# A change to a kernel

A Trainium2 kernel in Tile for eight cores. Each change is traced through the code before it is run; then its result is given, and at the end why.

## The inputs

From the reference program:

~~~python
D_MODEL = 1024
BATCH = 1
SEQ = 1024
DEPTH = 2
N_MIXERS = 2
RMS_EPS = 1e-6
LN_EPS = 1e-5
GMLP_EXPAND = 2
GMLP_WIDTH = GMLP_EXPAND * D_MODEL
GMLP_CHUNK = 128
GMLP_GROUPS = 8
GMLP_GROUP_WIDTH = GMLP_WIDTH // GMLP_GROUPS
HEAD_DIM = 64
HEADS_PER_GROUP = D_MODEL // HEAD_DIM
DILATED_GROUPS = ((128, 1), (512, 4), (2048, 16))
N_DIL_GROUPS = len(DILATED_GROUPS)
ATTN_WIDTH = HEADS_PER_GROUP * HEAD_DIM
ATTN_BLOCK = 128
ROPE_THETA = 10000.0
N_A_LAYERS = (DEPTH + 1) // 2
N_B_LAYERS = DEPTH // 2
kernel_name = "hybrid_gmlp_dilated_attn_trunk"
_drawn_inputs = setup_float32
def setup_float32(seed: int = 0) -> dict:
    key = jax.random.key(0)
    ks = jax.random.split(key, 12)
    D = D_MODEL
    x = jax.random.normal(ks[0], (BATCH, SEQ, D), jnp.float32)
    norm_pre = 1.0 + 0.05 * jax.random.normal(ks[1], (DEPTH, D), jnp.float32)
    norm_post = 1.0 + 0.05 * jax.random.normal(ks[2], (DEPTH, D), jnp.float32)
    a_w_in = jax.random.normal(ks[3], (N_A_LAYERS, D, 3 * GMLP_WIDTH), jnp.float32) * D ** -0.5
    a_ln_g = 1.0 + 0.05 * jax.random.normal(ks[4], (N_A_LAYERS, GMLP_WIDTH), jnp.float32)
    a_ln_b = 0.02 * jax.random.normal(ks[5], (N_A_LAYERS, GMLP_WIDTH), jnp.float32)
    a_w_s = jax.random.normal(ks[6], (N_A_LAYERS, GMLP_GROUPS, GMLP_CHUNK, GMLP_CHUNK), jnp.float32) * GMLP_CHUNK ** -0.5
    a_b_s = 1.0 + 0.1 * jax.random.normal(ks[7], (N_A_LAYERS, GMLP_GROUPS, GMLP_CHUNK), jnp.float32)
    a_w_out = jax.random.normal(ks[8], (N_A_LAYERS, GMLP_WIDTH, D), jnp.float32) * GMLP_WIDTH ** -0.5
    b_w_in = jax.random.normal(ks[9], (N_B_LAYERS, D, N_DIL_GROUPS * 3 * ATTN_WIDTH + ATTN_WIDTH), jnp.float32) * D ** -0.5
    b_w_out = jax.random.normal(ks[10], (N_B_LAYERS, ATTN_WIDTH, D), jnp.float32) * ATTN_WIDTH ** -0.5
    return {"x": x, "norm_pre": norm_pre, "norm_post": norm_post,
            "a_w_in": a_w_in, "a_ln_g": a_ln_g, "a_ln_b": a_ln_b, "a_w_s": a_w_s,
            "a_b_s": a_b_s, "a_w_out": a_w_out, "b_w_in": b_w_in, "b_w_out": b_w_out}
def setup_float32(seed=0):
    import zlib
    import numpy as np
    out = dict(_drawn_inputs(seed))
    spreads = {}
    factors = {'a_ln_b': 5.168}
    for name, (base, spread) in spreads.items():
        noise = np.random.default_rng([zlib.crc32(name.encode()), seed]).standard_normal(out[name].shape)
        drawn = base * np.exp(spread * noise) if base else spread * noise
        out[name] = __import__('jax').numpy.asarray(drawn.astype(out[name].dtype))
    for name, factor in factors.items():
        out[name] = (out[name] * factor).astype(out[name].dtype)
    return out
def setup_inputs():
    return {k: jnp.asarray(v).astype(jnp.bfloat16) for k, v in setup_float32(0).items()}
~~~

## The kernel

This version passes the check below.

~~~python
import numpy as np
import ml_dtypes
import concourse.bass as bass
from concourse import mybir
from concourse.replica_groups import get_cc_xor_peer_info
BF = mybir.dt.bfloat16
F32 = mybir.dt.float32
I32 = mybir.dt.int32
AF = mybir.ActivationFunctionType
OP = mybir.AluOpType
GROUPS = [list(range(8))]
D = 1024
S = 1024
BIG = 1e30
NEGINF = -3e38
LANES = 3
def input_shard_spec():
    m = ("core_a", "core_b", "hbm")
    return {
        "a_ln_g": (None, m),
        "a_ln_b": (None, m),
        "a_w_s": (None, m, None, None),
        "a_b_s": (None, m, None),
    }
def _tables():
    bf = ml_dtypes.bfloat16
    inv = (1.0 / (np.float32(10000.0) ** (np.arange(0, 64, 2, dtype=np.float32) / np.float32(64)))).astype(np.float32)
    ang = np.arange(S, dtype=np.float32)[:, None] * inv[None, :]
    cos = np.tile(np.cos(ang).T, (4, 1))
    sin = np.tile(np.sin(ang).T, (4, 1))
    rot = np.zeros((128, 128), np.float32)
    for h in range(2):
        for i in range(32):
            rot[h * 64 + 32 + i, h * 64 + i] = -1.0
            rot[h * 64 + i, h * 64 + 32 + i] = 1.0
    i = np.arange(128)[:, None]
    j = np.arange(128)[None, :]
    add = lambda ok: np.where(ok, 0.0, -BIG)
    cur, prev = j <= i, j >= i
    res = i % 4 == j % 4
    m01 = np.concatenate([add(prev), add(cur)], 1)
    m2 = np.concatenate([add(res), add(res & cur)], 1)
    small = np.concatenate([np.eye(128, dtype=np.float32), rot], 1).astype(bf)
    big = np.concatenate([cos, sin, m01, m2], 1).astype(bf)
    to_dil = (np.arange(32)[None, :] == i // 4).astype(np.float32)
    to_tok = (np.arange(131)[None, :] - 3 == 4 * (i % 32)).astype(np.float32)
    four = np.arange(4)[None, :]
    small = np.concatenate([small, to_tok.astype(bf)], 1)
    pair = np.concatenate([i % 64 == j % 64, to_dil, i % 4 == four, i // 32 == four, i % 32 == j % 32], 1).astype(np.float32)
    return small, big, pair
def kernel(tc, ins, outs):
    nc = tc.nc
    out = outs[0]
    x = ins["x"]
    PE, ACT, DVE, POOL, SP = nc.tensor, nc.scalar, nc.vector, nc.gpsimd, nc.sync
    small_np, big_np, pair_np = _tables()
    smalld = nc.inline_tensor(small_np, name="ktabs")
    bigd = nc.inline_tensor(big_np, name="ktabb")
    paird = nc.inline_tensor(pair_np, name="ktabp")
    pid = nc.sync.partition_id()
    with tc.sbuf_pool(name="per", bufs=1) as per, tc.sbuf_pool(name="rot2", bufs=2) as r2, tc.psum_pool(name="ps", bufs=1) as psp:
        def bank(shape=(128, 512), dt=F32, tag="ps", nm="bk"):
            return psp.tile(list(shape), dt, name=nm, tag=tag, bufs=6 if tag == "ps" else 2)
        small = per.tile([128, small_np.shape[1]], BF, name="small")
        big = per.tile([128, big_np.shape[1]], BF, name="big")
        ptab = per.tile([128, pair_np.shape[1]], F32, name="ptab")
        pair, to_dil, is_res, is_blk, quad = (ptab[:, a:b] for a, b in ((0, 128), (128, 160), (160, 164), (164, 168), (168, 296)))
        ident, rot, to_tok = small[:, 0:128], small[:, 128:256], small[:, 256:387]
        cos, sin = big[:, 0:1024], big[:, 1024:2048]
        m01, m2 = big[:, 2048:2304], big[:, 2304:2560]
        wout = per.tile([128, 16, D], BF, name="wout")
        bw = per.tile([128, 8, 10, 128], BF, name="bw")
        bwo = per.tile([128, 8, D], BF, name="bwo")
        mhalf = per.tile([128, 8], F32, name="mhalf")
        POOL.memset(mhalf[:], -0.5)
        ones = per.tile([128, 128], BF, name="ones")
        POOL.memset(ones[:], 1.0)
        wide = per.tile([128, 512], BF, name="wide")
        POOL.memset(wide[:], 0.0)
        gP = per.tile([128, 512], BF, name="gP")
        gQ = per.tile([128, 512], BF, name="gQ")
        gF = per.tile([128, 512], BF, name="gF")
        gF4 = per.tile([128, 256], BF, name="gF4")
        x1q = [per.tile([128, 256], F32, name=f"x1q{q}") for q in range(2)]
        xo = [per.tile([128, 512], BF, name=f"xo{h}") for h in range(2)]
        xq = [per.tile([128, 512], BF, name=f"xq{h}") for h in range(2)]
        x1 = [per.tile([128, 512], F32, name=f"x1{h}") for h in range(2)]
        s4 = [per.tile([128, 4], F32, name=f"s4{h}") for h in range(2)]
        h2T = [per.tile([128, 8, 8, 64], BF, name="h2T0"), per.tile([128, 8, 2, 8, 32], BF, name="h2T1")]
        st = per.tile([128, 8, 6], F32, name="st")
        stall = [per.tile([128, 8, 4, 6], F32, name=f"stall{h}") for h in range(2)]
        yR = [per.tile([128, 8, 2, 64], BF, name=f"yR{h}") for h in range(2)]
        h2s = [per.tile([128, 2, 4, 64], BF, name=f"h2s{h}") for h in range(2)]
        def rsqrt(pool, a, n, nm):
            y = pool.tile([128, n], F32, name="rq" + nm)
            POOL.tensor_tensor(y[:], a[:], mhalf[:, 0:n], OP.pow)
            return y
        class Exchange:
            def __init__(self, dst, pieces=1):
                self.dst = dst
                self.cm = tc.collective(replica_groups=GROUPS, shared_outs=[dst], sems=pieces)
                self.cc = self.cm.__enter__()
            def send(self, d_ap, s_ap, **kw):
                inc = self.cc.remote_dma_broadcast_einops(d_ap, s_ap, remote_sem=self.cc.sems[0], **kw)
                self.cc.wait_inc(self.cc.sems[0], inc, acquire=[self.dst])
                self.cm.__exit__(None, None, None)
            def send_pieces(self, d_aps, s_aps, **kw):
                incs = [self.cc.remote_dma_broadcast_einops(d, s, remote_sem=sem, **kw) for d, s, sem in zip(d_aps, s_aps, self.cc.sems)]
                for d, inc, sem in zip(d_aps, incs, self.cc.sems):
                    self.cc.wait_inc(sem, inc, acquire=[d])
                self.cm.__exit__(None, None, None)
        ms_cm = tc.manual_schedule(engines={mybir.EngineType.PE, mybir.EngineType.Activation, mybir.EngineType.DVE, mybir.EngineType.Pool})
        ms_cm.__enter__()
        pa_cm = tc.sbuf_pool(name="pa", bufs=1)
        pa = pa_cm.__enter__()
        pa2_cm = tc.sbuf_pool(name="pa2", bufs=2)
        pa2 = pa2_cm.__enter__()
        xn = pa.tile([128, 8, D], BF, name="xn")
        yA = [pa.tile([128, 8, 2, 64], BF, name=f"yA{h}") for h in range(2)]
        wv = pa.tile([128, 8, 256], BF, name="wv")
        wu = pa.tile([128, 8, 256], BF, name="wu")
        wz = pa.tile([128, 8, 256], BF, name="wz")
        g0 = pa.tile([128, 8], BF, name="g0")
        g0f = pa.tile([128, 8], F32, name="g0f")
        win = ins["a_w_in"]
        loads = []
        def load(dst, src):
            return SP.dma_start(dst, src)
        def big_load(dst, src):
            i = load(dst, src)
            if len(loads) >= LANES:
                tc.add_manual_dep(i.ins, loads[-LANES].ins.name, mybir.DependencyInfo(mybir.DependencyClass.Sync, mybir.DependencyReason.DATA), reason="few loads in flight")
            loads.append(i)
        def loadx(c):
            load(xn[:, c, :], x[0, c * 128:(c + 1) * 128, :])
        def loadw(t, off):
            load(t[:], win[0, :, bass.ds(pid * 256 + off, 256)].rearrange("(k p) n -> p k n", p=128))
        wsn = pa.tile([128, 128], BF, name="wsn")
        lng = pa.tile([128, 2], BF, name="lng")
        lnb = pa.tile([128, 2], BF, name="lnb")
        bsB = pa.tile([128, 128], BF, name="bsB")
        def halves(n):
            return slice(n * 64, n * 64 + 64), slice(n * 512, n * 512 + 512)
        smalls = []
        smalls.append(lambda: load(ptab[:], paird[:, :]))
        for n in range(2):
            ps_, cs = halves(n)
            smalls.append(lambda ps_=ps_, cs=cs: load(xo[0][ps_, :], x[0, bass.ds(pid * 64, 64), cs]))
            smalls.append(lambda ps_=ps_, cs=cs: load(gQ[ps_, :], ins["norm_pre"][1:2, cs].partition_broadcast(64)))
            smalls.append(lambda ps_=ps_, cs=cs: load(gP[ps_, :], ins["norm_post"][0:1, cs].partition_broadcast(64)))
        for n in range(2):
            ps_, cs = halves(n)
            for q in range(2):
                smalls.append(lambda n=n, q=q, cs=cs: load(xo[1][n * 64 + q * 32:n * 64 + q * 32 + 32, :], x[0, bass.ds(pid * 32 + 512 + 256 * q, 32), cs]))
            smalls.append(lambda ps_=ps_, cs=cs: load(gF[ps_, :], ins["norm_post"][1:2, cs].partition_broadcast(64)))
        with nc.allow_non_contiguous_dma(reason="small per-channel vectors"):
            loadx(0)
            load(small[:], smalld[:, :])
            loadx(1)
            load(g0[:], ins["norm_pre"][0, :].rearrange("(k p) -> p k", p=128))
            loadx(2)
            loadw(wv, 2048)
            loadx(3)
            loadx(4)
            loadw(wz, 4096)
            loadx(5)
            loadx(6)
            loadx(7)
            load(wsn[:], ins["a_w_s"][0, 0, :, :])
            load(lng[:], ins["a_ln_g"][0, :].rearrange("(c p) -> p c", p=128))
            load(lnb[:], ins["a_ln_b"][0, :].rearrange("(c p) -> p c", p=128))
            loadw(wu, 0)
            load(bsB[:], ins["a_b_s"][0, 0:1, :].partition_broadcast(128))
        wo3 = ins["a_w_out"][0].rearrange("(k p) n -> p k n", p=128)
        for k in range(16):
            big_load(wout[:, k, :], wo3[:, k, :])
            if k % 2:
                smalls.pop(0)()
        bwin = ins["b_w_in"][0]
        JS = [0, 1, 3, 4, 6, 7, 2, 5, 8, 9]
        for j, src in enumerate(JS):
            for k in range(0, 8, 4):
                big_load(bw[:, k:k + 4, j, :], bwin[k * 128:k * 128 + 512, bass.ds(pid * 128 + src * 1024, 128)].rearrange("(k p) n -> p k n", p=128))
            if smalls:
                smalls.pop(0)()
            if j == 1:
                big_load(big[:, 0:1024], bigd[:, 0:1024])
                big_load(big[:, 1024:2048], bigd[:, 1024:2048])
            if j == 3:
                load(big[:, 2048:2560], bigd[:, 2048:2560])
        while smalls:
            smalls.pop(0)()
        for c in range(4):
            load(gF4[c * 32:c * 32 + 32, :], ins["norm_post"][1:2, c * 256:c * 256 + 256].partition_broadcast(32))
        bo3 = ins["b_w_out"][0].rearrange("(k p) n -> p k n", p=128)
        for k in range(8):
            big_load(bwo[:, k, :], bo3[:, k, :])
        hT = pa.tile([128, 8, S], BF, name="hT")
        vsb = pa.tile([128, 8, 256], BF, name="vsb")
        vh = pa.tile([128, 8, 256], BF, name="vh")
        DVE.tensor_copy(g0f[:], g0[:])
        def fold(t, ks, eng):
            for k in ks:
                if eng is ACT:
                    ACT.activation(t[:, k, :], t[:, k, :], AF.Copy, scale=g0f[:, k:k + 1])
                else:
                    DVE.tensor_scalar(t[:, k, :], t[:, k, :], g0f[:, k:k + 1], None, OP.mult)
        rs_of = {}
        def sq_x(c, eng):
            junk = pa2.tile([128, D], BF, name="junk")
            ss = pa2.tile([128, 1], F32, name="ss", bufs=4)
            rs = pa2.tile([128, 1], F32, name="rs", bufs=4)
            if eng is ACT:
                ACT.activation(junk[:], xn[:, c, :], AF.Square, accum_out=ss[:])
            else:
                DVE.scalar_tensor_tensor(junk[:], xn[:, c, :], 1.0, xn[:, c, :], OP.mult, OP.mult, accum_out=ss[:])
            POOL.tensor_scalar(rs[:], ss[:], 1.0 / D, 1e-6, OP.mult, OP.add)
            POOL.tensor_tensor(rs[:], rs[:], mhalf[:, 0:1], OP.pow)
            rs_of[c] = rs
        tps = {}
        def scale_x(c):
            DVE.tensor_scalar(xn[:, c, :], xn[:, c, :], rs_of[c][:], None, OP.mult)
        def tr_x(c):
            tps[c] = bank((128, 8, 128), BF, nm="tp")
            for k in range(8):
                PE.transpose(tps[c][:, k, :], xn[:, c, k * 128:(k + 1) * 128], ident)
        def evac_x(c, eng):
            (DVE.tensor_copy if eng is DVE else ACT.copy)(hT[:, :, c * 128:(c + 1) * 128], tps[c][:])
        def vpart(c):
            vp = bank((128, 256))
            for k in range(8):
                PE.matmul(vp[:], hT[:, k, c * 128:(c + 1) * 128], wv[:, k, :], start=(k == 0), stop=(k == 7))
            ACT.activation(vsb[:, c, :], vp[:], AF.Gelu)
        def bn(c):
            DVE.bn_stats(st[:, c, :], vsb[:, c, :])
        def stats_send(ex, h):
            ex.send(stall[h][:].rearrange("p r c s -> p r (c s)"), st[:, 4 * h:4 * h + 4, :].rearrange("p c s -> p (c s)"), repeat="R p f -> S p R f")
        def proj_A(w, h, ct, mid=()):
            p = bank()
            for k in range(8):
                if k == 4:
                    for f in mid:
                        f()
                PE.matmul(p[:], w[:, k, ct * 128:(ct + 1) * 128], hT[:, k, h * 512:h * 512 + 512], start=(k == 0), stop=(k == 7))
            return p
        def zpart(h, ct, later=None):
            zp = proj_A(wz, h, ct)
            zt = pa2.tile([128, 512], BF, name="zt")
            ACT.activation(zt[:], zp[:], AF.Tanh, scale=0.5)
            zz = pa2.tile([128, 512], BF, name=f"zz{ct}")
            f = lambda: DVE.scalar_tensor_tensor(zz[:], zt[:], 1.0, zp[:], OP.add, OP.mult)
            f() if later is None else later.append(f)
            return zz
        vn = {}
        def vnorm_stats(h):
            mv = pa2.tile([128, 4, 2], F32, name="mv")
            for c in range(4):
                DVE.bn_aggr(mv[:, c, :], stall[h][:, :, c, :])
            ve = pa2.tile([128, 4], F32, name="ve")
            DVE.tensor_scalar(ve[:], mv[:, :, 1], 1e-5, None, OP.add)
            vn[h] = mv, rsqrt(pa2, ve, 4, "v")
        def vnorm(h):
            mv, rsv = vn[h]
            nmr = pa2.tile([128, 4], F32, name="nmr")
            def one(c):
                DVE.tensor_scalar(vh[:, 4 * h + c, :], vsb[:, 4 * h + c, :], rsv[:, c:c + 1], nmr[:, c:c + 1], OP.mult, OP.add)
            return [lambda: DVE.scalar_tensor_tensor(nmr[:], mv[:, :, 0], -1.0, rsv[:], OP.mult, OP.mult)] + [lambda c=c: one(c) for c in range(4)]
        def spatial(h, ct, zz):
            sp = bank((128, 4, 128))
            for c in range(4):
                PE.matmul(sp[:, c, :], vh[:, 4 * h + c, ct * 128:(ct + 1) * 128], wsT[:], start=True, stop=True)
            sv = pa2.tile([128, 4, 128], BF, name="sv")
            DVE.scalar_tensor_tensor(sv[:], sp[:], hg[:, ct:ct + 1], t2[:, ct:ct + 1, :].to_broadcast([128, 4, 128]), OP.mult, OP.add)
            svz = pa2.tile([128, 512], BF, name=f"svz{ct}")
            DVE.tensor_tensor(svz[:], sv[:].rearrange("p c t -> p (c t)"), zz[:], OP.mult)
            return svz
        ugs = {}
        def upart(h, ct, svz, mid=()):
            up = proj_A(wu, h, ct, mid)
            ug = pa2.tile([128, 512], BF, name="ug")
            ACT.activation(ug[:], up[:], AF.Gelu)
            ugs[h, ct] = ug
            if svz is not None:
                umul(h, ct, svz)
        def umul(h, ct, svz):
            ug = ugs[h, ct]
            if h == 0:
                DVE.tensor_tensor(yA[h][:, :, ct, :], ug[:].rearrange("p (s t) -> p s t", s=8), svz[:].rearrange("p (s t) -> p s t", s=8), OP.mult)
            else:
                a, b = (t[:].rearrange("p (q s t) -> p s q t", q=2, s=8) for t in (ug, svz))
                DVE.tensor_tensor(yA[h][:, :, ct, :].rearrange("p s (q t) -> p s q t", q=2), a, b, OP.mult)
        def out_proj(h, mid=()):
            y2 = bank(tag="oz", nm="y2")
            for kk in range(16):
                if kk == 5:
                    for f in mid:
                        f()
                for n in range(2):
                    PE.matmul(y2[n * 64:n * 64 + 64, :], yR[h][:, kk // 2, kk % 2, :], wout[:, kk, n * 512:(n + 1) * 512], start=(kk == 0), stop=(kk == 15))
            return y2
        def mid_norm(h, mid=(), fill=()):
            y2 = out_proj(h, mid)
            s3 = s4[h]
            yp = r2.tile([128, 512], BF, name="yp")
            DVE.tensor_tensor(yp[:], y2[:], gP[:], OP.mult)
            junkb = r2.tile([128, 512], BF, name="junk5")
            ACT.activation(junkb[:], yp[:], AF.Square, accum_out=s3[:, 2:3])
            junk = r2.tile([128, 512], BF, name="junk5")
            ACT.activation(junk[:], y2[:], AF.Square, accum_out=s3[:, 0:1])
            junkc = r2.tile([128, 512], BF, name="junk6")
            DVE.scalar_tensor_tensor(junkc[:], yp[:], 2.0, xo[h][:], OP.mult, OP.mult, accum_out=s3[:, 1:2])
            if h == 1:
                ex_h2[1] = Exchange(h2T[1][:], 2)
            yield
            pp = bank((128, 4), tag="oz", nm="pp")
            PE.matmul(pp[:], pair, s3[:], start=True, stop=True)
            c3 = r2.tile([128, 4], F32, name="c3")
            a = r2.tile([128, 1], F32, name="a0")
            DVE.tensor_scalar(a[:], pp[:, 0:1], 1.0 / D, 1e-6, OP.mult, OP.add)
            DVE.tensor_scalar(c3[:], pp[:], 1.0 / D, None, OP.mult)
            sx = r2.tile([128, 1], F32, name="sx")
            DVE.tensor_scalar(sx[:], pp[:, 3:4], 1.0 / D, 1e-6, OP.mult, OP.add)
            rs = rsqrt(r2, a, 1, "m")
            yq = r2.tile([128, 512], BF, name="yq")
            DVE.tensor_tensor(yq[:], yp[:], gQ[:], OP.mult)
            for _ in range(2):
                fill and fill.pop(0)()
            t = r2.tile([128, 1], F32, name="tm")
            DVE.tensor_scalar(t[:], c3[:, 2:3], rs[:], c3[:, 1:2], OP.mult, OP.add)
            v = r2.tile([128, 1], F32, name="vm")
            DVE.tensor_scalar(v[:], t[:], rs[:], sx[:], OP.mult, OP.add)
            rs2 = rsqrt(r2, v, 1, "n")
            for _ in range(2):
                fill and fill.pop(0)()
            r12 = r2.tile([128, 1], F32, name="r12")
            DVE.tensor_tensor(r12[:], rs[:], rs2[:], OP.mult)
            d1 = r2.tile([128, 128], BF, name="d1")
            d2 = r2.tile([128, 128], BF, name="d2")
            DVE.tensor_scalar(d2[:], ident, rs2[:], None, OP.mult)
            DVE.tensor_scalar(d1[:], ident, r12[:], None, OP.mult)
            yield
            tph = bank((128, 4, 2, 64), tag="oz", nm="tph")
            for dj in range(4):
                PE.matmul(tph[:, dj, :, :].rearrange("p n t -> p (n t)"), xq[h][:, dj * 128:dj * 128 + 128], d2[:], start=True, stop=False)
                PE.matmul(tph[:, dj, :, :].rearrange("p n t -> p (n t)"), yq[:, dj * 128:dj * 128 + 128], d1[:], start=False, stop=True)
            ACT.copy(h2s[h][:].rearrange("p n d t -> p d n t"), tph[:])
            if h == 0:
                ex_h2[h].send_pieces([h2T[h][:, 4 * n:4 * n + 4] for n in range(2)], [h2s[h][:, n] for n in range(2)], repeat="R p k t -> S p k R t")
            else:
                ex_h2[h].send_pieces([h2T[h][:, 4 * n:4 * n + 4] for n in range(2)], [h2s[h][:, n].rearrange("p k (q t) -> p k q t", q=2) for n in range(2)], repeat="R p k q t -> S p k q R t")
            while fill:
                fill.pop(0)()
            DVE.scalar_tensor_tensor(x1[h][:], yp[:], rs[:], xo[h][:], OP.mult, OP.add)
            if h == 1:
                for q in range(2):
                    for c in range(4):
                        r0 = c // 2 * 64 + q * 32
                        SP.dma_start(x1q[q][c * 32:c * 32 + 32, :], x1[1][r0:r0 + 32, c % 2 * 256:c % 2 * 256 + 256])
            yield
        def a2a(ex, h):
            ex.send(yR[h][:].rearrange("p r c t -> p r (c t)"), yA[h][:].rearrange("p r c t -> p r (c t)"), rearrange="R P S F -> S P R F")
        ex_h2 = {}
        wsm = pa.tile([128, 128], BF, name="wsm")
        wsT = pa.tile([128, 128], BF, name="wsT")
        hbs = pa.tile([128, 128], F32, name="hbs")
        hg = pa.tile([128, 2], F32, name="hg")
        hb = pa.tile([128, 2], F32, name="hb")
        t2 = pa.tile([128, 2, 128], F32, name="t2")
        def spatial_weight():
            wsTp = bank((128, 128), BF, nm="wsTp")
            PE.transpose(wsTp[:], wsm[:], ident)
            DVE.tensor_copy(wsT[:], wsTp[:])
            DVE.tensor_scalar(hbs[:], bsB[:], 0.5, None, OP.mult)
            DVE.tensor_scalar(hg[:], lng[:], 0.5, None, OP.mult)
            DVE.tensor_scalar(hb[:], lnb[:], 0.5, None, OP.mult)
        def spatial_bias():
            rsp = bank((128, 128))
            PE.matmul(rsp[:], ones[:], wsT[:], start=True, stop=True)
            for ct in range(2):
                DVE.scalar_tensor_tensor(t2[:, ct, :], rsp[:], hb[:, ct:ct + 1], hbs[:], OP.mult, OP.add)
        def own_tokens(h):
            DVE.tensor_tensor(xq[h][:], xo[h][:], gQ[:], OP.mult)
            junk = r2.tile([128, 512], BF, name="junk5")
            ACT.activation(junk[:], xo[h][:], AF.Square, accum_out=s4[h][:, 3:4])
        warm = pa.tile([128, 1], F32, name="warm")
        ACT.activation(warm[:], mhalf[:, 0:1], AF.Gelu)
        ex = Exchange(stall[0][:])
        scratch = bank(nm="scratch")
        for _ in range(9):
            PE.matmul(scratch[:], ones[:], wide[:], start=True, stop=True)
        sq_x(0, ACT)
        sq_x(1, ACT)
        scale_x(0)
        tr_x(0)
        scale_x(1)
        DVE.tensor_copy(g0f[:], g0[:])
        sq_x(2, ACT)
        tr_x(1)
        evac_x(0, DVE)
        fold(wv, range(0, 5), DVE)
        fold(wv, range(5, 8), ACT)
        sq_x(3, ACT)
        scale_x(2)
        sq_x(4, ACT)
        vpart(0)
        evac_x(1, DVE)
        tr_x(2)
        vpart(1)
        sq_x(5, ACT)
        evac_x(2, DVE)
        scale_x(3)
        tr_x(3)
        bn(0)
        vpart(2)
        sq_x(6, ACT)
        evac_x(3, DVE)
        scale_x(4)
        tr_x(4)
        bn(1)
        sq_x(7, ACT)
        vpart(3)
        scale_x(5)
        tr_x(5)
        POOL.affine_select(wsm[:], wsn[:], [[-1, 128]], OP.is_ge, 0.0, base=0, channel_multiplier=1)
        fold(wz, range(0, 8), DVE)
        bn(2)
        bn(3)
        stats_send(ex, 0)
        evac_x(4, DVE)
        fold(wu, range(0, 4), ACT)
        scale_x(6)
        zz0 = zpart(0, 0, zf0 := [])
        tr_x(6)
        evac_x(5, DVE)
        scale_x(7)
        fold(wu, range(4, 8), ACT)
        spatial_weight()
        ex = Exchange(yR[0][:])
        zz1 = zpart(0, 1, zf0)
        evac_x(6, ACT)
        vnorm_stats(0)
        spatial_bias()
        tr_x(7)
        upart(0, 0, None)
        for f in vnorm(0):
            f()
        zf0.pop(0)()
        svs = [spatial(0, 0, zz0)]
        zf0.pop(0)()
        svs.append(spatial(0, 1, zz1))
        umul(0, 0, svs[0])
        upart(0, 1, svs[1])
        a2a(ex, 0)
        vpart(4)
        evac_x(7, DVE)
        bn(4)
        vpart(5)
        bn(5)
        vpart(6)
        bn(6)
        vpart(7)
        bn(7)
        ex = Exchange(stall[1][:])
        stats_send(ex, 1)
        own_tokens(0)
        m0 = mid_norm(0, (), fill := [])
        ex_h2[0] = Exchange(h2T[0][:], 2)
        vnorm_stats(1)
        next(m0)
        z10 = zpart(1, 0, zf := [])
        fill[:0] = vnorm(1) + zf
        next(m0)
        z11 = zpart(1, 1, zf)
        fill.append(zf[1])
        upart(1, 0, None, [lambda: next(m0)])
        svs = [spatial(1, 0, z10), spatial(1, 1, z11)]
        umul(1, 0, svs[0])
        upart(1, 1, svs[1])
        ex = Exchange(yR[1][:])
        a2a(ex, 1)
        pa2_cm.__exit__(None, None, None)
        pa_cm.__exit__(None, None, None)
        with tc.sbuf_pool(name="pb", bufs=1, reuse_waits="tile") as pb, tc.sbuf_pool(name="pb2", bufs=2, reuse_waits="tile") as pb2:
            qk = {(g, w): pb.tile([128, S], BF, name=f"qk{g}{w}") for g in range(3) for w in range(2)}
            V0 = pb.tile([128, 8, 128], BF, name="V0")
            V12 = pb.tile([128, 8, 2, 128], BF, name="V12")
            zzb = [pb.tile([128, 512], BF, name=f"zzb{h}") for h in range(2)]
            yB = [pb.tile([128, 512], BF, name=f"yB{h}") for h in range(2)]
            yR2 = pb.tile([128, 8, 64], BF, name="yRb")
            yRq = pb.tile([128, 2, 8, 32], BF, name="yRq")
            xf = wout[:, 0:4, :].rearrange("p a (b f) -> p (a b) f", b=2)
            xfq = wout[:, 4:8, :].rearrange("p a (b f) -> p (a b) f", b=4).rearrange("p (q r) f -> p q r f", q=2)
            def hk(h, k):
                return h2T[h][:, k].rearrange("p r t -> p (r t)") if h == 0 else h2T[h][:, k].rearrange("p q r t -> p (q r t)")
            def perm(ap):
                return ap.rearrange("p (i r) -> p r i", r=4)
            roped = {}
            def P(hf, g, w, *mid):
                p = bank()
                for k in range(8):
                    if k == 6:
                        for f in mid:
                            f()
                    PE.matmul(p[:], bw[:, k, g * 2 + w, :], hk(hf, k), start=(k == 0), stop=(k == 7))
                raw = pb2.tile([128, 512], BF, name="raw")
                ACT.copy(raw[:], p[:])
                ra = pb2.tile([128, 512], BF, name="ra")
                rb = pb2.tile([128, 512], BF, name="rb")
                ts_ = slice(hf * 512, hf * 512 + 512)
                DVE.tensor_tensor(rb[:], raw[:], sin[:, ts_], OP.mult)
                while rests:
                    rests.pop(0)()
                exps()
                (DVE if hf == 0 else POOL).tensor_tensor(ra[:], raw[:], cos[:, ts_], OP.mult)
                roped[hf, g, w] = ra, rb
            def R(hf, g, w):
                ra, rb = roped[hf, g, w]
                rp = bank()
                PE.matmul(rp[:], rot, rb[:], start=True, stop=True)
                if g == 0:
                    DVE.tensor_tensor(qk[g, w][:, hf * 512:hf * 512 + 512], rp[:], ra[:], OP.add)
                else:
                    dv = qk[g, w][:].rearrange("p (r n i) -> p r n i", r=4, n=2)[:, :, hf, :]
                    DVE.tensor_tensor(dv, perm(rp[:]), perm(ra[:]), OP.add)
            def qblocks(hf, g):
                if g == 0:
                    return [(b - 4 * hf, b, b > 0) for b in range(4 * hf, 4 * hf + 4)]
                return [(r, 2 * r + hf, hf == 1) for r in range(4)]
            def scores(hf, g, e, mx, zs, split):
                q, kx = qk[g, 0], qk[g, 1]
                mk = m2 if g == 2 else m01
                blks = qblocks(hf, g)[e:e + 2]
                tl = [bank(nm="s0"), bank(nm="s1")]
                for i, (li, qb, hp) in enumerate(blks):
                    k0, nn = (qb * 128 - 128, 256) if hp else (qb * 128, 128)
                    for h in range(2):
                        hs = slice(h * 64, h * 64 + 64)
                        PE.matmul(tl[h][:, i * 256:i * 256 + nn], q[hs, qb * 128:qb * 128 + 128], kx[hs, k0:k0 + nn], start=(i == 0), stop=True, skip_group_check=True)
                sc = {}
                nm = pb2.tile([128, 2, 2], F32, name="nm", bufs=3)
                def maxima(i):
                    li, qb, hp = blks[i]
                    nn = 256 if hp else 128
                    for h in range(2):
                        sc[h, li] = pb2.tile([128, 256], F32, name="sc", bufs=8)
                        DVE.tensor_tensor_reduce(sc[h, li][:, 0:nn], tl[h][:, i * 256:i * 256 + nn], mk[:, 256 - nn:256], 1.0, NEGINF, OP.add, OP.max, accum_out=mx[:, h * 4 + li:h * 4 + li + 1])
                def rest():
                    maxima(1)
                    DVE.tensor_scalar(nm[:], mx.rearrange("p (h b) -> p h b", h=2)[:, :, e:e + 2], -0.125, None, OP.mult)
                maxima(0)
                if split:
                    rests.append(rest)
                else:
                    rest()
                def one(h, li, nn):
                    pt = pb2.tile([128, 256], BF, name="pt", bufs=26) if nn == 256 else pb2.tile([128, 128], BF, name="ps", bufs=18)
                    ACT.activation(pt[:, 0:nn], sc[h, li][:, 0:nn], AF.Exp, bias=nm[:, h, li - e:li - e + 1], scale=0.125, accum_out=zs[:, h * 4 + li:h * 4 + li + 1])
                    pts[hf, g, h, li] = pt
                for li, qb, hp in blks:
                    for h in range(2):
                        pend.append(lambda h=h, li=li, nn=256 if hp else 128: one(h, li, nn))
            pend = []
            rests = []
            def exps(n=4):
                while pend and n:
                    pend.pop(0)()
                    n -= 1
            pts = {}
            def to_dilated(S0, MZ):
                ex_ = pb2.tile([128, 4, 4, 4], F32, name="exd")
                DVE.tensor_tensor(ex_[:], S0[:].rearrange("p (c b) -> p b c", b=4).unsqueeze(3).to_broadcast([128, 4, 4, 4]),
                                  is_res.unsqueeze(1).unsqueeze(1).to_broadcast([128, 4, 4, 4]), OP.mult)
                def move():
                    bm = bank((128, 16), nm="bm")
                    for b in range(4):
                        PE.matmul(bm[32 * b:32 * b + 32, :], to_dil, ex_[:, b, :, :].rearrange("p c r -> p (c r)"), start=True, stop=True, tile_position=(0, 32 * b))
                    DVE.tensor_copy(MZ[:, :, 0, :], bm[:].rearrange("p (s x) -> p s x", s=2))
                return move
            def weights(MZ):
                M = pb2.tile([128, 8], F32, name="Mj")
                DVE.tensor_reduce(M[:], MZ[:, 0, :, :].rearrange("p g x -> p x g"), mybir.AxisListType.X, OP.max)
                d = pb2.tile([128, 3, 8], F32, name="dj")
                DVE.tensor_tensor(d[:], MZ[:, 0, :, :], M[:].unsqueeze(1).to_broadcast([128, 3, 8]), OP.subtract)
                e = pb2.tile([128, 3, 8], F32, name="ej")
                exps(2)
                ACT.activation(e[:], d[:], AF.Exp, scale=0.125)
                exps()
                yield
                w = pb2.tile([128, 3, 8], F32, name="wj")
                DVE.tensor_tensor(w[:], e[:], MZ[:, 1, :, :], OP.mult)
                zt = pb2.tile([128, 8], F32, name="zj")
                DVE.tensor_reduce(zt[:], w[:].rearrange("p g x -> p x g"), mybir.AxisListType.X, OP.add)
                DVE.reciprocal(zt[:], zt[:])
                a = pb2.tile([128, 3, 8], F32, name="aj")
                DVE.scalar_tensor_tensor(a[:], e[:], 0.5, zt[:].unsqueeze(1).to_broadcast([128, 3, 8]), OP.mult, OP.mult)
                yield a
            def to_tokens(a):
                ex_ = pb2.tile([128, 4, 4, 2], BF, name="ext")
                DVE.tensor_tensor(ex_[:], a[:, 0, :].rearrange("p (h r) -> p r h", h=2).unsqueeze(2).to_broadcast([128, 4, 4, 2]),
                                  is_blk.unsqueeze(1).unsqueeze(3).to_broadcast([128, 4, 4, 2]), OP.mult)
                def move():
                    bm = bank((128, 8), nm="bm")
                    for r in range(4):
                        PE.matmul(bm[:], to_tok[:, 3 - r:131 - r], ex_[:, r, :, :].rearrange("p b h -> p (b h)"), start=(r == 0), stop=(r == 3))
                    a0 = pb2.tile([128, 4, 2], F32, name="a0t")
                    DVE.tensor_copy(a0[:].rearrange("p b h -> p (b h)"), bm[:])
                    return a0
                return move
            def diagonals(hf, g, ag, eng=DVE):
                dg = {}
                for li, qb, hp in qblocks(hf, g):
                    for h in range(2):
                        dg[li, h] = pb2.tile([128, 128], BF, name="dg", bufs=24)
                        (DVE if li == 3 else eng).tensor_scalar(dg[li, h][:], ident, ag(h, li), None, OP.mult)
                return dg
            def weighted_banks(hf, g, dg):
                units = [(li, qb, kb, 128 * (hp and kb == qb)) for li, qb, hp in qblocks(hf, g) for kb in ((qb - 1, qb) if hp else (qb,))]
                for u0 in range(0, len(units), 2):
                    us = units[u0:u0 + 2]
                    tp = bank((128, 2, 2, 128), nm="tw")
                    for u, (li, qb, kb, off) in enumerate(us):
                        for h in range(2):
                            PE.matmul(tp[:, u, h, :], pts[hf, g, h, li][:, off:off + 128], dg[li, h][:], start=True, stop=True, skip_group_check=True)
                    n = len(us)
                    pw = pb2.tile([128, 2, 2, 128], BF, name="pw", bufs=12)
                    turn[0] += 1
                    (ACT.copy if turn[0] % 3 else DVE.tensor_copy)(pw[:, 0:n], tp[:, 0:n])
                    yield g, pw, us
            turn = [0]
            def add_values(O, bk, started, q=None):
                g, pw, us = bk
                for u, (li, qb, kb, off) in enumerate(us):
                    for h in range(2):
                        hs = slice(h * 64, h * 64 + 64)
                        lv = V0[:, kb, hs] if g == 0 else V12[:, kb, g - 1, hs]
                        if g == 0:
                            c = li if q is None else li % 2
                            dst, p = O[hs, c * 128:c * 128 + 128], pw[:, u, h, :]
                        elif q is None:
                            dst, p = perm(O[hs, :])[:, li, :], pw[:, u, h, :]
                        else:
                            dst, p = perm(O[hs, 0:256])[:, li, :], pw[:, u, h, q * 64:q * 64 + 64]
                        PE.matmul(dst, lv, p, start=h not in started, stop=True, skip_group_check=True)
                        started.add(h)
            def v0proj(hf, *mid):
                vp = bank((128, 512))
                for b in range(4):
                    if b == 3 - hf:
                        for f in mid:
                            f()
                    for k in range(8):
                        PE.matmul(vp[:, b * 128:b * 128 + 128], hk(hf, k)[:, b * 128:b * 128 + 128], bw[:, k, 6, :], start=(k == 0 and b == 0), stop=(k == 7), skip_group_check=True)
                return lambda eng: eng(V0[:, 4 * hf:4 * hf + 4, :].rearrange("p b n -> p (b n)"), vp[:])
            def v12proj(hf, r0):
                vp = bank((128, 2, 256))
                for e in range(2):
                    for k in range(8):
                        PE.matmul(vp[:, e, :], hk(hf, k)[:, r0 + e::4], bw[:, k, 7:9, :].rearrange("p j n -> p (j n)"), start=(k == 0 and e == 0), stop=(k == 7), skip_group_check=True)
                vdst = V12[:].rearrange("p (r n) g k -> p r n (g k)", n=2)[:, r0:r0 + 2, hf, :]
                return lambda eng: eng(vdst, vp[:])
            def zproj(hf):
                p = bank(nm="zb")
                for k in range(8):
                    PE.matmul(p[:], bw[:, k, 9, :], hk(hf, k), start=(k == 0), stop=(k == 7))
                zt = pb2.tile([128, 512], BF, name="ztb", bufs=1)
                yield
                ACT.activation(zt[:], p[:], AF.Tanh, scale=0.5)
                yield
                DVE.scalar_tensor_tensor(zzb[hf][:], zt[:], 1.0, p[:], OP.add, OP.mult)
                yield
            def gather0(ex, srcs):
                cc = ex.cc
                for arm in tc.SwitchCoreId([mybir.EngineType.Pool], n=128):
                    r = arm.logical % 8
                    to = get_cc_xor_peer_info(arm.logical, r)
                    for q in range(2):
                        cc.remote_dma(xfq[:, q, r, :], srcs[q][:], remote_sem=cc.sems[q], pid=to.peer_pid, routing_id=to.peer_routing_id, dma_engine_mask=to.peer_dma_mask)
                    if r == 0:
                        inc = sum(get_cc_xor_peer_info(arm.logical + p, p).peer_dma_mask.bit_count() for p in range(8))
                        for q in range(2):
                            cc.wait_inc(cc.sems[q], inc, acquire=[xfq[:, q]])
                ex.cm.__exit__(None, None, None)
                ov = out[0].rearrange("(h r t) f -> h t r f", h=4, t=32)
                for q in range(2):
                    for c in range(4):
                        (SP, ACT)[c % 2].dma_start(ov[2 + q][:, :, c * 256:c * 256 + 256], xfq[c * 32:c * 32 + 32, q])
            def finish_quarter(q):
                o2 = bank((128, 256), tag="oz", nm="o2q")
                for k in range(8):
                    for c in range(4):
                        PE.matmul(o2[c * 32:c * 32 + 32, :], yRq[:, q, k, :], bwo[:, k, c * 256:c * 256 + 256], start=(k == 0), stop=(k == 7), tile_position=(0, 32 * c))
                yield
                ss = pb2.tile([128, 1], F32, name="ssq")
                junk = pb2.tile([128, 256], BF, name="junkq", bufs=1)
                ACT.activation(junk[:], o2[:], AF.Square, accum_out=ss[:])
                og = pb2.tile([128, 256], F32, name="ogq")
                DVE.tensor_tensor(og[:], o2[:], gF4[:], OP.mult)
                yield
                pp = bank((128, 4), nm="ppq")
                PE.matmul(pp[:, 0:1], quad, ss[:], start=True, stop=True)
                a = pb2.tile([128, 1], F32, name="aq")
                DVE.tensor_scalar(a[:], pp[:, 0:1], 1.0 / D, 1e-6, OP.mult, OP.add)
                rs = rsqrt(pb2, a, 1, "q")
                x2 = pb2.tile([128, 256], BF, name="x2q")
                DVE.scalar_tensor_tensor(x2[:], og[:], rs[:], x1q[q][:], OP.mult, OP.add)
                yield x2
            def finish(hf, mid=(), fill=()):
                o2 = bank(tag="oz", nm="o2")
                for k in range(8):
                    if k == 6:
                        for f in mid:
                            f()
                    for n in range(2):
                        PE.matmul(o2[n * 64:n * 64 + 64, :], yR2[:, k, :], bwo[:, k, n * 512:(n + 1) * 512], start=(k == 0), stop=(k == 7))
                ss = pb2.tile([128, 1], F32, name="ssb")
                junk = pb2.tile([128, 512], BF, name="junkb", bufs=1)
                ACT.activation(junk[:], o2[:], AF.Square, accum_out=ss[:])
                ex = Exchange(xf)
                yield
                pp = bank((128, 4), tag="oz", nm="ppb")
                PE.matmul(pp[:, 0:1], pair, ss[:], start=True, stop=True)
                a = pb2.tile([128, 1], F32, name="ab")
                DVE.tensor_scalar(a[:], pp[:, 0:1], 1.0 / D, 1e-6, OP.mult, OP.add)
                og = pb2.tile([128, 512], F32, name="og", bufs=1)
                DVE.tensor_tensor(og[:], o2[:], gF[:], OP.mult)
                rs = rsqrt(pb2, a, 1, "b")
                for f in fill:
                    f()
                yield
                x2 = pb2.tile([128, 512], BF, name="x2", bufs=1)
                DVE.scalar_tensor_tensor(x2[:], og[:], rs[:], x1[hf][:], OP.mult, OP.add)
                ex.send(xf, x2[:], repeat="R p f -> S p R f")
                ov = out[0].rearrange("(h r t) f -> h t r f", h=2, t=64)
                for n in range(2):
                    SP.dma_start(ov[0][:, :, n * 512:(n + 1) * 512], xf[n * 64:n * 64 + 64, :, :])
                yield
            def front(hf, t1, t2, t3, t4):
                S0 = pb2.tile([128, 16], F32, name="S0")
                MZ = pb2.tile([128, 2, 3, 8], F32, name="MZ")
                def Sc(g, e, split=False):
                    mx, zs = (S0[:, 0:8], S0[:, 8:16]) if g == 0 else (MZ[:, 0, g, :], MZ[:, 1, g, :])
                    return lambda: scores(hf, g, e, mx, zs, split)
                def Ro(g, w):
                    return lambda: R(hf, g, w)
                moves = []
                def dil():
                    moves.append(to_dilated(S0, MZ))
                def undil():
                    moves[0]()
                P(hf, 0, 0)
                t1()
                P(hf, 0, 1, Ro(0, 0))
                t2()
                P(hf, 1, 0, Ro(0, 1))
                t3()
                P(hf, 1, 1, Ro(1, 0), Sc(0, 0, True))
                t4()
                if hf == 0:
                    side = mid_norm(1, [exps, Ro(1, 1), Sc(0, 2)], [Sc(1, 2), lambda: None, lambda: P(hf, 2, 1, Ro(2, 0))])
                    next(side)
                    P(hf, 2, 0, Sc(1, 0, True))
                    next(side)
                    v0proj(hf, Ro(2, 1), dil)(ACT.copy)
                    exps()
                    next(side)
                    Sc(2, 0)()
                    v12proj(hf, 0)(DVE.tensor_copy)
                    Sc(2, 2)()
                    exps()
                    undil()
                    w = weights(MZ)
                    next(w)
                else:
                    P(hf, 2, 0, Ro(1, 1), Sc(0, 2, True))
                    P(hf, 2, 1, Ro(2, 0), Sc(1, 0, True))
                    side = finish(0, [exps, Sc(1, 2), Ro(2, 1), dil])
                    next(side)
                    exps()
                    v0 = v0proj(hf, Sc(2, 0), exps)
                    Sc(2, 2)()
                    v0(DVE.tensor_copy)
                    undil()
                    w = weights(MZ)
                    next(w)
                    v12proj(hf, 0)(DVE.tensor_copy)
                    next(side)
                z = zproj(hf)
                next(z)
                next(z)
                v12 = v12proj(hf, 2)
                a = next(w)
                move0 = to_tokens(a)
                d1 = diagonals(hf, 1, lambda h, li: a[:, 1, h * 4 + li:h * 4 + li + 1])
                d2 = diagonals(hf, 2, lambda h, li: a[:, 2, h * 4 + li:h * 4 + li + 1], POOL)
                for _ in side:
                    pass
                return move0, d1, d2, [lambda: v12(ACT.copy), lambda: next(z)]
            def tail(hf, move0, d1, d2, late):
                O = bank(tag="oz", nm="O")
                started = set()
                bks = []
                def run(g, dg):
                    for bk in weighted_banks(hf, g, dg):
                        bks.append(bk)
                        if len(bks) > 3 and len(bks) % 2 == 0:
                            for b in bks[-4:-2]:
                                add_values(O, b, started)
                        yield
                turn[0] = 0
                yield from run(1, d1)
                for f in late:
                    f()
                a0 = move0()
                d0 = diagonals(hf, 0, lambda h, li: a0[:, li, h:h + 1])
                yield from run(2, d2)
                yield from run(0, d0)
                ex = Exchange(yR2[:])
                for bk in bks[-2:]:
                    add_values(O, bk, started)
                DVE.tensor_tensor(yB[hf][:], O[:], zzb[hf][:], OP.mult)
                ex.send(yR2[:], yB[hf][:].rearrange("p (s t) -> p s t", s=8), rearrange="R P S F -> S P R F")
            none = lambda: None
            def tail_quarters(move0, d1, d2, late):
                bks = []
                Oq = [bank(tag="oz", nm="Oq")]
                started = set()
                def run(gen, n=4):
                    for _, bk in zip(range(n), gen):
                        bks.append(bk)
                        if len(bks) > 5 and len(bks) % 2 == 0:
                            for b in bks[-6:-4]:
                                add_values(Oq[0], b, started, 0)
                turn[0] = 0
                g1 = weighted_banks(1, 1, d1)
                run(g1, 2)
                late[0]()
                run(g1, 2)
                a0 = move0()
                d0 = diagonals(1, 0, lambda h, li: a0[:, li, h:h + 1])
                run(weighted_banks(1, 2, d2))
                late[1]()
                g0 = weighted_banks(1, 0, d0)
                run(g0, 2)
                ex = Exchange(yRq[:], 2)
                late = [bk for _, bk in zip(range(2), g0)]
                for b in bks[-4:]:
                    add_values(Oq[0], b, started, 0)
                def send(q):
                    c = slice(q * 256, q * 256 + 256)
                    DVE.tensor_tensor(yB[1][:, c], Oq[q][:, 0:256], zzb[1][:, c], OP.mult)
                    inc = ex.cc.remote_dma_broadcast_einops(yRq[:, q], yB[1][:, c].rearrange("p (s t) -> p s t", s=8), remote_sem=ex.cc.sems[q], rearrange="R P S F -> S P R F")
                    ex.cc.wait_inc(ex.cc.sems[q], inc, acquire=[yRq[:, q]])
                send(0)
                Oq.append(bank(tag="oz", nm="Oq"))
                started = set()
                for b in bks[:8] + late:
                    add_values(Oq[1], b, started, 1)
                send(1)
                ex.cm.__exit__(None, None, None)
                ex = Exchange(xfq, 2)
                scratch = bank(nm="scratch")
                for _ in range(3):
                    PE.matmul(scratch[:], ones[:], wide[:], start=True, stop=True)
                f = [finish_quarter(q) for q in range(2)]
                next(f[0])
                next(f[0])
                next(f[1])
                x2 = [next(f[0])]
                next(f[1])
                x2.append(next(f[1]))
                ms_cm.__exit__(None, None, None)
                gather0(ex, x2)
            tl0 = tail(0, *front(0, none, lambda: own_tokens(1), none, none))
            def some(n):
                return lambda: [next(tl0, None) for _ in range(n)]
            tail_quarters(*front(1, some(3), some(3), some(3), some(4)))
~~~

## The check

Each version is built for the chip and then run in the instruction-level simulator with its race detector on. The run must end, and the outputs must be finite and agree with the reference within bounds. A version can fail by a data race, a semaphore race, a deadlock, NaN or inf, wrong values, a read of memory that it has not written, or a refusal by the build. The simulator fills memory that was never written with NaN and refuses most reads of bytes that still belong to an earlier tile. Tile gives a tile its slot at its first write; tiles of one tag take their slots in the order in which the code first writes them, while other ready work may be reordered; a deadlock over slots is found when the kernel is built.

## Change 1, to the kernel above

~~~diff
--- before.py
+++ after.py
@@ -504,13 +504,15 @@
                     PE.matmul(p[:], bw[:, k, g * 2 + w, :], hk(hf, k), start=(k == 0), stop=(k == 7))
                 raw = pb2.tile([128, 512], BF, name="raw")
                 ACT.copy(raw[:], p[:])
+                if hf == 1:
+                    exps(2)
                 ra = pb2.tile([128, 512], BF, name="ra")
                 rb = pb2.tile([128, 512], BF, name="rb")
                 ts_ = slice(hf * 512, hf * 512 + 512)
                 DVE.tensor_tensor(rb[:], raw[:], sin[:, ts_], OP.mult)
                 while rests:
                     rests.pop(0)()
-                exps()
+                exps(4 - 2 * hf)
                 (DVE if hf == 0 else POOL).tensor_tensor(ra[:], raw[:], cos[:, ts_], OP.mult)
                 roped[hf, g, w] = ra, rb
             def R(hf, g, w):
@@ -726,7 +728,6 @@
                 rs = rsqrt(pb2, a, 1, "b")
                 for f in fill:
                     f()
-                yield
                 x2 = pb2.tile([128, 512], BF, name="x2", bufs=1)
                 DVE.scalar_tensor_tensor(x2[:], og[:], rs[:], x1[hf][:], OP.mult, OP.add)
                 ex.send(xf, x2[:], repeat="R p f -> S p R f")
~~~

### Trace

1. Hunks in order.
   - Hunk 1, in `P`: after `ACT.copy(raw[:], p[:])`, half 1 now calls `exps(2)`. It touches the queue `pend`, and through `one` the tiles `sc`, `nm`, `pt` and a column of `zs`.
   - Hunk 2, same function: `exps()` after the `rests` loop becomes `exps(4 - 2 * hf)`, so 4 for half 0 and 2 for half 1.
   - Hunk 3, in `finish`: the `yield` between the `fill` loop and `x2` goes. It touches `x2`, `xf`, the send of the Exchange opened there, and the output DMAs.

2. Half 0 of hunks 1 and 2: `hf == 1` is false and `4 - 0 = 4` is the default of `exps(n=4)`. The instruction stream of front(0)'s `P` calls is therefore unchanged.

3. What do the moved exponentials read? `one` issues `ACT.activation(pt..., sc[h, li]..., AF.Exp, bias=nm[:, h, li - e:li - e + 1], ...)`. `nm` is created in `scores`. Its only writer is in `rest`: `DVE.tensor_scalar(nm[:], mx..., -0.125, None, OP.mult)`. With `split` true, `scores` runs `maxima(0)`, does `rests.append(rest)`, and appends four lambdas to `pend`. So between `scores` and the `rests` loop the four lambdas are queued while `nm` has no writer in the code yet.

4. Can older entries in `pend` absorb the early two? Count front(0).
   - `P(0,1,1)` queues 4 and drains 4: 0 left.
   - `mid_norm(1)` runs `exps` on an empty queue, then `Sc(0,2)`: 4.
   - `P(0,2,0)` adds 4 and drains 4: 4 left.
   - Fill `Sc(1,2)`: 8. Fill `P(0,2,1)` drains 4: 4.
   - `exps()` after `v0proj`: 0.
   - `Sc(2,0)` and `Sc(2,2)`: 8; `exps()`: 4; `weights` runs `exps(2)` then `exps()`: 0.
   
   The queue is empty when front(1) starts, and `tail` adds nothing to it.

5. Run front(1). `P(1,0,0)`, `P(1,0,1)` and `P(1,1,0)` carry no `Sc`, so both calls find an empty list. `P(1,1,1, Ro(1,0), Sc(0,0,True))` runs its mids at `k == 6`: `blks` are li 0 and 1, `maxima(0)` writes `sc[0,0]` and `sc[1,0]`, one `rest` waits, and `pend` holds (0,0), (1,0), (0,1), (1,1) as (h, li). After `ACT.copy(raw...)`, `exps(2)` issues `one(0,0)` and `one(1,0)`. Their inputs `sc[0,0]` and `sc[1,0]` exist, so no key error arises. Their biases are `nm[:, 0, 0:1]` and `nm[:, 1, 0:1]`. Only afterwards does `rests.pop(0)()` issue the DVE write of this `nm`.

6. Could a dependency put the DVE write first? Dependencies follow the access history in code order. The read comes first, so the later write is at most a write after that read, and no edge makes the activation wait for it. The tile gets its slot at its first write, which has not been traced. An earlier `nm` of the same tag is another tile, so its contents cannot serve. The activation therefore reads bytes never written as this tile, or bytes still owned by an earlier one. The printed code does not show whether the builder objects earlier to an unwritten operand.

7. Later trips: `P(1,1,1)` drains 2 + 2, leaving 0. `P(1,2,0, ..., Sc(0,2,True))` and `P(1,2,1, ..., Sc(1,0,True))` start from an empty queue and repeat the same early read, each on a new `nm`.

8. Hunk 3: does removing the yield skip or repeat anything? `finish(0)` is advanced by two `next(side)` calls, then `for _ in side: pass`. The second `next` now also performs `x2`, `ex.send` and the DMAs, stopping at the last yield; the final loop ends it. `x2` reads `og`, `rs` and `x1[0]`, the last written in `mid_norm(0)`. `xf` lies in `wout[:, 0:4, :]`, whose readers in `out_proj(1)` were issued in front(0), before `Exchange(xf)`, which has not moved. `next(side)` comes after `undil` and the first part of `weights`; the send now moves ahead of `zproj`, the second part of `weights` and the diagonals, none of which touches `og`, `rs`, `x1[0]`, `x2` or `xf`, so this removes no wait. This hunk closes on these lines.

9. Weighing: hunk 3 and half 0 are sound. Hunk 1 reads `nm` before its only write, certainly and on every schedule, first in `P(1,1,1)`. The forecast is a refused read of unwritten or foreign bytes; a build refusal of the unallocated operand is the lesser alternative, and NaN would be the symptom only if the read were let through.

Verdict before the run: it reads memory that it has not written, or goes out of bounds (chance of passing: 3 in 100).

### Result

The version read memory that it had not written, or went out of bounds.

~~~text
concourse.bass_interp.WorkerFailure: Worker process crashed during simulation: 1 (exit code 1), 2 (exit code 1), 3 (exit code 1), 4 (exit code 1), 5 (exit code 1), 6 (exit code 1), 7 (exit code 1), 8 (exit code 1)
Worker 1 raised RuntimeError: Attempt to read data for sbuf tensor nm_1479 (id: 285) accessed memory that's potentially conflicting with
- nm_1030 (line 542, id: 192)
~~~

## Trying a fix

Steps 5 and 6 found this. The message's reader is `nm_1479` (id 285), whose bytes may still belong to `nm_1030` (line 542, id 192), an earlier tile of that tag. The repair must issue `rest`, the writer of `nm`, before half 1's early `exps(2)`.

~~~diff
--- before.py
+++ after.py
@@ -506,4 +506,6 @@
                 ACT.copy(raw[:], p[:])
                 if hf == 1:
+                    while rests:
+                        rests.pop(0)()
                     exps(2)
                 ra = pb2.tile([128, 512], BF, name="ra")
~~~

In half 1 the second maxima and `nm` now precede both early exponentials, and the old loop finds `rests` empty. At most four entries wait, within the eight `sc` slots. The new order puts `rest` ahead of `rb` on DVE, but it needs only score banks already issued, so no cycle arises. The remaining risk is a fault that the first one hid, in the earlier send of `finish(0)`; its operands are all written before it, so a pass is likely. Chance of passing: 90 in 100.

The patched version passed the check.

The pass confirms that issuing `rest` before the early `exps(2)` removes the refused read; the patched version was not run on a chip. The patch cures the fault. In the message `nm_1479` is the tile that is read; the reader is the activation in `one`. The values that the first pair needs come from `maxima(0)` alone, but the one write of `nm` follows `maxima(1)`, so the pair waits for both, as it did in the kernel before the change. On ScalarE the order is also what it was before the change: the copy to `raw`, then the four exponentials. Of hunk 1 only the place of `rest`, now ahead of `rb` on DVE, is left. Draining `rests` is not the only possible repair: writing the first block's part of `nm` right after `maxima(0)` would also give the first pair its bias. No other printed `exps` call needs mending. The removed `yield` was never run alone.

## Why change 1 failed

The deciding rule is stated in the check: a tile gets its slot at its first write, and the simulator refuses most reads of bytes that still belong to an earlier tile. In the kernel before the change, `exps()` stood after the `rests` loop, so every bias had its writer issued first.

On a chip (not run) nothing would order the activation after the DVE write, since per the Trainium skill's architecture page engines synchronise only through semaphores. A stale bias would give wrong exponentials and sums, so a chip is harmed too.

The trace in hindsight. The forecast was right. Steps 4 and 5 decided it, and both hold: the recount of `pend` for front(0) agrees with step 4 and ends at 0, so the early `exps(2)` has no older entries to take.

The result settles two doubts of step 6: the builder let the unwritten operand through, and the simulator refused the read over bytes of an earlier `nm` instead of returning NaN. Step 8 cleared the removed `yield`; the patched version keeps that edit and passes, which supports it in the simulator. No step rested on a left-out line.

To carry over. When queued work such as `pend` is drained earlier, count what the queue holds there and check that every operand of each drained item, the bias tile included, has its writer already issued and not still waiting in another queue such as `rests`.
